# A change to a kernel

A Trainium2 kernel in Tile. Each change is traced through the code before it is run; then its result is given, and at the end why.

## The inputs

From the reference program:

~~~python
D_MODEL = 1024
BATCH = 1
SEQ = 256
DEPTH = 1
W_MIX = 1024
N_BRANCH = 3
W_A = W_MIX
H_A = 4
DH_A = W_A // H_A
MLSTM_CHUNK = 64
QK_CONV = 4
W_B = W_MIX
CONF_K = 31
W_C = W_MIX
H_C = 8
DH_C = W_C // H_C
G_C = 2
HPG_C = H_C // G_C
KV_W = G_C * DH_C
CMP_LEN = 32
CMP_STRIDE = 16
CMP_HIDDEN = 256
SLC_LEN = 64
N_SLC = 16
WINDOW = 512
NSA_QBLOCK = 64
NEG = -1e30
IN_SPLITS = (W_A, W_A, W_A, W_A, W_A, H_A, H_A,
             W_B, W_B, W_B,
             W_C, KV_W, KV_W, KV_W, KV_W, KV_W, KV_W, 3 * H_C, W_C,
             N_BRANCH * D_MODEL)
N_IN = sum(IN_SPLITS)
F_GATE_OFFSET = 5 * W_A + H_A
kernel_name = 'hybrid_mlstm_conformer_nsa_trunk'
_first_inputs = setup_inputs
_narrow_inputs = setup_inputs
~~~

The reference program's inputs, by name, type and shape:

~~~text
x: float32 [1, 256, 1024]
c: float32 [1, 1024]
w_ada: float32 [1, 1024, 3072]
b_ada: float32 [1, 3072]
norm_pre: float32 [1, 1024]
norm_post: float32 [1, 1024]
w_in: float32 [1, 1024, 14880]
b_in: float32 [1, 14880]
mlstm_conv_w: float32 [1, 4, 2048]
mlstm_conv_b: float32 [1, 2048]
mlstm_norm: float32 [1, 1024]
conf_dw_w: float32 [1, 31, 1024]
conf_dw_b: float32 [1, 1024]
conf_ln_g: float32 [1, 1024]
conf_ln_b: float32 [1, 1024]
nsa_cmp_pe: float32 [1, 2, 32, 128]
nsa_cmp_w1: float32 [1, 2, 4096, 256]
nsa_cmp_w2: float32 [1, 2, 256, 128]
w_branch: float32 [1, 3, 1024, 1024]
w_out: float32 [1, 1024, 1024]
~~~

## The kernel

This version passes the check below. Parts that the changes do not touch are left out, as marked.

~~~python
import collections
from contextlib import ExitStack
import numpy as np
import concourse.bass as bass
import concourse.tile as tile
from concourse import mybir
from concourse._compat import with_exitstack
from concourse.masks import make_identity
F32 = mybir.dt.float32
F32R = mybir.dt.float32r
AF = mybir.ActivationFunctionType
OP = mybir.AluOpType
AX = mybir.AxisListType
S = 256
D = 1024
KT = D // 128
H_A = 4
H_C = 8
CONF_K = 31
QK_CONV = 4
N_ADA = 3 * D
SIZES = dict(aq=1024, ak=1024, av=1024, ao=1024, az=1024, ai=4, af=4, ba=1024, bb=1024, bz=1024,
             cq=1024, ckc=256, cvc=256, cks=256, cvs=256, ckw=256, cvw=256, cg=24, cz=1024, mg=3072)
OFF = {}
# ... lines 25 to 28 left out
N_IN = _o
VROW = ("av", "cv", "az", "ao", "mg")
COLS = dict(av=("av",), cv=("cvs", "cvw"), az=("az",), ao=("ao",), mg=("mg",))
ORDER = [(n, 0) for n in ("ckc", "cvc", "cks", "ckw")] + [("cv", 0), ("cv", 1)] + [("cq", i) for i in range(4)]
# ... lines 33 to 40 left out
GROUP = {ng: i for i, ng in enumerate(ORDER)}
AI, AFG, CG, N_MISC = 0, 4, 8, 32
VB_MG = 1024 + 512 + N_MISC
VB_AZ = VB_MG + 3 * D
VB_AO = VB_AZ + D
PAR = {}
# ... lines 47 to 52 left out
NPAR = _c
NEARLY = 56
CATCH = 7
BRANCHES = ((2, "c"), (0, "a"), (1, "b"))
AHEAD = {2: ((0, 1), ()), 0: ((0,), (1,)), 1: ((0, 1), ())}
HEAT = (10, 0)
LEAD = 2
BANKS = dict(mm=3, sd=3, ml=2)
BIG, MID = 10, 3
RAWS, HIS, LOS = 4, 3, 3
GAP = 600.0
SLACK = 250.0
BACKLOG = 1500.0
ROOM = dict(act=900.0, dve=900.0)
class Loom:
    HOP = {"pe": 250.0, "act": 130.0, "dve": 150.0, "dma": 0.0}
    OWN = {"pe": 0.0, "act": 140.0, "dve": 125.0, "dma": 0.0}
# ... lines 70 to 83 left out
    def alloc(self, tile, tag, bufs):
        ring = self.rings.setdefault(tag, dict(free=[0.0] * bufs, live=collections.deque()))
        if not ring["free"]:
            old = ring["live"].popleft()
            ring["free"].append(self.last.get(old, 0.0))
        self.floor[tile.tensor.name] = min(ring["free"])
        ring["free"].remove(min(ring["free"]))
        ring["live"].append(tile.tensor.name)
        return tile
    def drop(self, *tiles):
        for t in tiles:
            for ring in self.rings.values():
                if t.tensor.name in ring["live"]:
                    ring["live"].remove(t.tensor.name)
                    ring["free"].append(self.last.get(t.tensor.name, 0.0))
    def slot(self, tag, n=1):
        while tag in self.rings and len(self.rings[tag]["free"]) < n and not self.forcing:
            yield self.now() + 300
        if tag in self.rings and len(self.rings[tag]["free"]) >= n:
            yield sorted(self.rings[tag]["free"])[n - 1] + self.HOP["pe"]
    @staticmethod
    def span(ap):
        return ap.offset, ap.offset + sum(n_ * abs(s_) - abs(s_) for s_, n_ in list(ap.ap)[1:]) + 1
    def when(self, engine, ap):
        known = self.due.get(ap.tensor.name)
        if not known:
            return 0.0
        lo, hi = self.span(ap)
        t = 0.0
        for (a, b), (end, by) in known.items():
            if a < hi and lo < b:
                t = max(t, end + (self.HOP if by != engine else self.OWN)[engine])
        return t
    def until(self, engine, *aps):
        return max(self.when(engine, a) for a in aps) + (SLACK if engine == "pe" else 0.0)
    def done(self, engine, start, cost, outs, ins):
        for a in ins:
            start = max(start, self.when(engine, a))
# ... lines 122 to 138 left out
    def clocked(self, start, cost):
        w = int(start // 3413)
        while self.window < w:
            self.cold = self.busy < (0.9 if self.cold else 0.5) * 3413
            self.busy = 0.0
            self.window += 1
        self.busy += cost * (2 if self.cold else 1)
        return cost * (2 if self.cold else 1)
    @staticmethod
    def width(a):
        return int(np.prod(a.shape[1:]))
    def issue(self, engine, op, fn, args, kw):
        inst = self.pin(fn(*args, **kw))
        named = dict(kw)
# ... lines 153 to 178 left out
    def load(self, queue, dst, src):
        self.pin(queue.dma_start(dst, src))
        bytes_ = 128 * 4 * self.width(dst) if dst.shape[0] == 128 else 0
        start = max(self.free["dma"], self.floor.get(dst.tensor.name, 0.0) + 1270)
        self.free["dma"] = end = self.done("dma", start, bytes_ / 400, [dst], [])
        self.due[dst.tensor.name][self.span(dst)] = (end + 900, "dma")
    def room(self, engine):
        return self.free[engine] - ROOM[engine]
    def now(self):
        return self.free["pe"]
    def weave(self):
        while True:
            full = self.free["dve"] > self.now() + BACKLOG
            task = next((t for t in self.tasks if t[0] <= self.now() and not (full and t[3] == 3)), None)
            if task is None:
                break
            self.step(task)
        while self.fill and self.free["dve"] < self.now() + GAP:
            self.step(self.fill[0])
            if self.fill[0][2]:
                self.fill.pop(0)
    def step(self, task):
        try:
            task[0] = next(task[1])
        except StopIteration:
            task[2] = True
            if task in self.tasks:
                self.tasks.remove(task)
    def spawn(self, gen, rank=2):
        task = [0.0, gen, False, rank]
        i = next((i for i, t in enumerate(self.tasks) if t[3] > rank or (t[3] == rank == 1)), len(self.tasks))
        self.tasks.insert(i, task)
        return task
    def need(self, task):
        self.forcing += 1
        while not task[2]:
            self.step(task)
        self.forcing -= 1
    def calm(self, engine, ap):
        yield self.until(engine, ap)
        while self.run and not self.forcing:
            yield self.now() + 300
    def after(self, *tasks):
        for t in tasks:
            while not t[2]:
                if self.forcing:
                    self.need(t)
                else:
                    yield self.now() + 300
class Line:
    def __init__(self, loom, engine, name):
        self.loom, self.engine, self.name = loom, engine, name
    def __getattr__(self, op):
        fn = getattr(self.engine, op)
        return lambda *args, **kw: self.loom.issue(self.name, op, fn, args, kw)
@with_exitstack
def trunk(ctx: ExitStack, tc, xtok, wada, wave0, wgrp, wmisc, w1, wbr, wout, par, vbias, out):
    nc = tc.nc
    const = ctx.enter_context(tc.tile_pool(name="const", bufs=1))
    mid = ctx.enter_context(tc.tile_pool(name="mid", bufs=MID))
    vrow = ctx.enter_context(tc.tile_pool(name="vrow", bufs=2))
    raws = ctx.enter_context(tc.tile_pool(name="raws", bufs=RAWS))
    his = ctx.enter_context(tc.tile_pool(name="his", bufs=HIS))
    los = ctx.enter_context(tc.tile_pool(name="los", bufs=LOS))
    big = ctx.enter_context(tc.tile_pool(name="big", bufs=BIG))
    work = ctx.enter_context(tc.tile_pool(name="work", bufs=2))
    dram = ctx.enter_context(tc.tile_pool(name="dram", bufs=1, space=bass.MemoryType.DRAM))
    psum = ctx.enter_context(tc.tile_pool(name="psum", bufs=4, space=bass.MemoryType.PSUM))
# ... lines 247 to 250 left out
    def bigt(name, dt=F32, shape=None):
        return big.tile(shape or [128, KT, S], dt, name=name, tag="big")
    def midt(name, shape):
        return mid.tile(shape, F32, name=name, tag="mid")
    def vbt(name):
        return vrow.tile([128, D], F32, name=name, tag="vb")
    def bank(name, kind="mm"):
        return loom.alloc(psum.tile([128, 512], F32, name=name, tag=kind, bufs=BANKS[kind]), kind, BANKS[kind])
    def ringt(pool_, shape, name, tag, bufs, dt=F32):
        return loom.alloc(pool_.tile(shape, dt, name=name, tag=tag, bufs=bufs), tag, bufs)
    def rawt(shape, name):
        return ringt(raws, shape, name, "raw", RAWS)
    def mm(o, l, r, start, stop, **kw):
        return pe.matmul(o, l, r, start=start, stop=stop, **kw)
    def flip(o, a):
        return pe.transpose(o, a, ident)
    ones = const.tile([128, 128], F32, name="ones")
    pool.memset(ones, 1.0)
    eps = const.tile([128, 1], F32, name="eps")
    pool.memset(eps, 1e-6)
    warm = const.tile([128, 1], F32, name="warm")
    def heat(n):
        ps = bank("ps_heat")
        for _ in range(n):
            mm(ps[:, 0:128], ones, ones, True, True)
        drop(ps)
    x_sb = bigt("x_sb", shape=[128, 2, D])
    p_sb = const.tile([128, NPAR], F32, name="p_sb")
# ... lines 279 to 283 left out
    def pc(name, i=0, n=1):
        return p_sb[:, PAR[name] + i:PAR[name] + i + n]
    ident = const.tile([128, 128], F32, name="ident")
    make_identity(nc, ident)
    cb = const.tile([128, D], F32, name="cb")
    def causal(o, rows_ge_cols, fill):
        pool.affine_select(out=o, in_=o, compare_op=OP.is_ge, fill=fill, base=0,
                           pattern=[[-1, 128]] if rows_ge_cols else [[1, 128]],
                           channel_multiplier=1 if rows_ge_cols else -1)
    upper = const.tile([128, 128], F32, name="upper")
    pool.memset(upper, 1.0)
    causal(upper, False, 0.0)
    m_dec = const.tile([128, S], F32, name="m_dec")
    pool.memset(m_dec, 0.0)
    causal(m_dec[:, 0:128], False, 1e30)
    msk0 = const.tile([128, 272], F32, name="msk0")
    msk1 = const.tile([128, 528], F32, name="msk1")
# ... lines 301 to 304 left out
    keep = const.tile([128, 2, 16], F32, name="keep")
    pool.memset(keep, 1.0)
    for m, b, f in ((msk0[:, 256:272], 0, -1e30), (msk1[:, 384:400], 1, -1e30),
                    (keep[:, 0], 0, 0.0), (keep[:, 1], 1, 0.0)):
        pool.affine_select(out=m, in_=m, compare_op=OP.is_ge, fill=f, base=128 * b - 31,
                           pattern=[[-16, 16]], channel_multiplier=1)
    def split(raw, hi, lo):
        yield until("act", raw)
        act.copy(hi, raw)
        yield until("dve", hi)
        dve.tensor_tensor(lo, raw, hi, op=OP.subtract)
    order = []
    vb_a = {}
    def load_vb_a(n):
        vb_a[n] = vbt("vb_" + n)
        at = VB_AZ if n == "az" else VB_AO
        loom.load(nc.sync, vb_a[n], vbias[:, at:at + D].broadcast_to([128, D]))
# ... lines 322 to 327 left out
    def load_vb(b):
        vb_mg[b] = vbt("vb_mg")
        loom.load(nc.sync, vb_mg[b], vbias[:, VB_MG + D * b:VB_MG + D * b + D].broadcast_to([128, D]))
    for b, _ in BRANCHES:
        order.append(lambda b=b: load_vb(b))
# ... lines 333 to 336 left out
    vb_kv = const.tile([128, 512 + N_MISC], F32, name="vb_kv")
    wm = work.tile([128, KT * N_MISC], F32, name="wm", tag="mv_")
# ... lines 339 to 367 left out
        hi = ringt(his, [128, 1024], "w_hi", "hi", HIS, F32R)
        lo = ringt(los, [128, 1024], "w_lo", "lo", LOS, F32R)
        def work_():
            yield from split(raw, hi, lo)
            if last:
                drop(raw)
                held[0] -= 1
                prefetch()
        ready.append((key, hi, lo, spawn(work_(), 0)))
    def part(name, *i):
        while (loads or halves) and len(ready) < 1 + LEAD:
            stage()
        key, hi, lo, task = ready.popleft()
        assert key == (name,) + i, (key, name, i)
        need(task)
        return hi, lo
    def rsqrt(v, r, t):
        dve.reciprocal(r, v)
        act.activation(r, r, AF.Sqrt)
        yield until("dve", r)
        dve.tensor_tensor(t, r, v, op=OP.mult)
        dve.scalar_tensor_tensor(t, t, -0.5, r, op0=OP.mult, op1=OP.mult)
        dve.scalar_tensor_tensor(r, t, 1.5, r, op0=OP.add, op1=OP.mult)
    def at_once(gen):
        for _ in gen:
            pass
    xn = bigt("xn")
    xnf = xn.rearrange("p k s -> p (k s)")
    ss, r, v = [work.tile([128, 2], F32, name=f"x{n}", bufs=1) for n in "srv"]
    rrow = const.tile([128, S], F32, name="rrow")
    def evac_late(i):
        act.mul(xn[:, 2 * i:2 * i + 2], ptr[i].rearrange("p (k s) -> p k s", k=2), -0.5)
        drop(ptr[i])
    def evac_x(i, j):
        dve.tensor_tensor(xn[:, 2 * i + j], ptr[i][:, S * j:S * j + S], rrow, op=OP.mult)
        if j:
            drop(ptr[i])
    ptr = [bank("ps_x", "ml")]
    ps_cb = [bank("ps_cb", "sd") for _ in range(2)]
    def flip_x(k, t):
        flip(ptr[k // 2][:, 256 * (k % 2) + 128 * t:256 * (k % 2) + 128 * t + 128], x_sb[:, t, 128 * k:128 * k + 128])
# ... lines 409 to 416 left out
    act.activation(r, ss, AF.Sqrt, bias=eps, scale=1.0 / D)
# ... lines 418 to 431 left out
    adac = const.tile([128, 24], F32, name="adac")
    def ada_dot(row, j):
        return dve.scalar_tensor_tensor(row, row, 1.0, cb, op0=OP.mult, op1=OP.mult, accum_out=adac[:, j:j + 1])
# ... lines 435 to 437 left out
    acol = const.tile([128, 8], F32, name="acol")
    bcol = const.tile([128, 8], F32, name="bcol")
# ... lines 440 to 454 left out
        hi = [ringt(his, [128, 1024], "w_hi", "hi", HIS, F32R) for _ in range(2)]
        lo = [ringt(los, [128, 1024], "w_lo", "lo", LOS, F32R) for _ in range(2)]
# ... lines 457 to 462 left out
            def scale_mm(js):
                for j in js:
                    mm(ps_a[:, 0:128], raw[:, 0, 128 * j:128 * j + 128], pc("c", j).broadcast_to([128, 128]),
                       j == 0, j == KT - 1)
# ... lines 467 to 521 left out
        def w0(f, j, w, x, start, stop):
            c = (f % 4) * 256 + j * 128
            mm(banks[f][:, j * S:(j + 1) * S], w[f // 4][:, c:c + 128], x[:, k], start, stop, skip_group_check=True)
# ... lines 525 to 533 left out
    gather4 = const.tile([128, 32], F32, name="gather4")
# ... lines 535 to 538 left out
    def u_gen():
        for f in range(8):
            sg = ringt(work, [128, S], "sg", "t256", 2)
            act.activation(sg, banks[f][:, S:2 * S], AF.Sigmoid, bias=pc("b_bb", f))
            yield until("dve", sg) if f > 2 else 0.0
            dve.scalar_tensor_tensor(u[:, f, 1:], banks[f][:, 0:S], pc("b_ba", f), sg, op0=OP.add, op1=OP.mult)
            drop(banks[f], sg)
            if f > 2:
                yield loom.now()
# ... lines 548 to 553 left out
    for i in range(3):
        a = gather4 if i else ident[:, 0:32]
        dve.tensor_tensor(gather4, a, ident[:, 32 * i + 32:32 * i + 64], op=OP.add)
    def feat(o, hi, lo, x_hi, x_lo):
        for k in range(KT):
            w = hi[:, k * 128:k * 128 + 128]
            mm(o, w, x_hi[:, k], k == 0, False)
            mm(o, w, x_lo[:, k], False, False)
            if k % 2 == 1:
                weave()
        for k in range(KT):
            mm(o, lo[:, k * 128:k * 128 + 128], x_hi[:, k], False, k == KT - 1)
            if k % 4 == 3:
                weave()
    def group_feat(name, i, evac):
        g = GROUP[name, i]
        for j in range(2):
            hi, lo = part("wgrp", g)
            ps = bank("ps_f")
            feat(ps[:, 0:S], hi, lo, h_hi, h_lo)
            evac(2 * i + j, ps[:, 0:S], pc("b_in", 2 * g + j))
# ... lines 575 to 591 left out
    def group_tok(name, c, evac):
        tok(lambda i: ("wgrp", GROUP[name, 2 * c + i]), h_hi, h_lo, evac)
    def evac_fn(dst, fn=AF.Identity):
        def f(t, ps, b):
            act.activation(dst(t), ps, fn, bias=b)
        return f
# ... lines 598 to 612 left out
    def conv_gen():
        for f in range(0, 8, 2):
            if f == 2:
                need(g_u)
            yield from dwconv([u[:, f], u[:, f + 1]], lambda e: u[:, f + e, 1:], CONF_K,
                              lambda j, e: pc("cw", j * 8 + f + e), lambda e: pc("cb", f + e), "acc")
    def fold(a):
        dve.tensor_tensor(a[:, 0:2], a[:, 0:2], a[:, 2:4], op=OP.add)
        dve.tensor_tensor(a[:, 0], a[:, 0], a[:, 1], op=OP.add)
    def lnorm_gen():
# ... lines 623 to 649 left out
        v, r, n = [work.tile([128, 2], F32, name=f"rc{i}", bufs=1) for i in range(3)]
# ... lines 651 to 667 left out
    def conf_tail(y_hi, y_lo):
        for h in range(2):
            yield until("act", u[:, 4 * h + 3, 1:])
            for k in range(4 * h, 4 * h + 4):
                act.activation(u[:, k, 1:], u[:, k, 1:], AF.Silu, bias=pc("lnb", k), scale=pc("lng", k))
            for k in range(4 * h, 4 * h + 4, 2):
                yield until("dve", u[:, k + 1, 1:])
                dve.tensor_tensor(zb[:, k:k + 2], zb[:, k:k + 2], u[:, k:k + 2, 1:], op=OP.mult)
                yield from ysplit(zb, y_hi, y_lo, k)
    def ysplit(y, y_hi, y_lo, k):
        yield until("act", y[:, k:k + 2])
        act.copy(y_hi[:, k:k + 2], y[:, k:k + 2])
        yield until("dve", y_hi[:, k:k + 2])
        dve.tensor_tensor(y_lo[:, k:k + 2], y[:, k:k + 2], y_hi[:, k:k + 2], op=OP.subtract)
    def raw_slot():
        held[1] += 1
        while held[0] + held[1] > RAWS:
            yield loom.now() + 300
    def raw_free(raw):
        drop(raw)
        held[1] -= 1
        prefetch()
    def gate_gen():
# ... lines 691 to 699 left out
        gp = const.tile([128, 8], F32, name="gp")
# ... lines 701 to 706 left out
        grow = const.tile([8, 128], F32, name="grow")
# ... lines 708 to 710 left out
        scratch = dram.tile([8, 128], F32, name="scratch")
# ... lines 712 to 715 left out
    kk = [const.tile([128, 528], F32, name=f"kk{g}") for g in range(2)]
    vtok = midt("vtok", [128, 2, 2, 256])
    vcmp = [const.tile([128, 128], F32R, name=f"vcmp{g}") for g in range(2)]
    for g in range(2):
        pool.memset(vcmp[g].bitcast(F32), 0.0)
    def cmp_gen(j):
# ... lines 722 to 728 left out
        def load(c):
            w = rawt([128, 8, 256], "w1_raw")
            loom.load(nc.sync, w, w1[4 * j + c])
            return w
# ... lines 733 to 753 left out
        hid = work.tile([128, 64], F32, name="hid", tag="hid")
# ... lines 755 to 758 left out
        t = work.tile([128, 64], F32, name="gt", tag="gt")
# ... lines 760 to 763 left out
        act.activation(t, t, AF.Tanh, scale=0.7978845608028654)
# ... lines 765 to 792 left out
    def cmp_both():
        yield from cmp_gen(1)
        yield from cmp_gen(0)
    tokm = const.tile([128, 2, N_MISC], F32, name="tokm")
    gsig = const.tile([128, 2, 24], F32, name="gsig")
    acols = const.tile([128, 2, 4], F32, name="acols")
    thr = const.tile([128, 2, 4], F32, name="thr")
    mrow = const.tile([128, S], F32, name="mrow")
    pool.memset(mrow, 0.0)
    mspread = midt("mspread", [128, 4 * S])
    def misc_gen():
# ... lines 804 to 806 left out
        for k in range(KT):
            q = k % 4
            mm(ps[32 * q:32 * q + 32, 0:S], wm[:, N_MISC * k:N_MISC * k + N_MISC], h_f[:, k], k < 4, k >= 4,
               tile_position=(0, 32 * q), skip_group_check=True)
        parts_ = ringt(work, [128, S], "parts_", "mu", 1)
        yield until("act", ps)
        act.copy(parts_, ps[:, 0:S])
        drop(ps)
        yield until("pe", parts_)
        yield from loom.slot("ml")
        ps = bank("ps_m", "ml")
        for t in range(2):
            mm(ps[:, N_MISC * t:N_MISC * t + N_MISC], parts_[:, 128 * t:128 * t + 128], gather4, True, True)
        yield until("dve", ps)
        dve.tensor_tensor(tokm, ps[:, 0:2 * N_MISC].rearrange("p (t n) -> p t n", t=2),
                          vb_kv[:, None, 512:].broadcast_to([128, 2, N_MISC]), op=OP.add)
        drop(ps)
        yield until("act", tokm)
# ... lines 825 to 828 left out
        def small(name):
            return work.tile([128, 2, 4], F32, name=name, tag=name, bufs=1)
# ... lines 831 to 835 left out
        r = small("lf_r")
        dve.tensor_scalar(r, e, 2.0, None, op0=OP.add)
        dve.reciprocal(r, r)
        s = small("lf_s")
# ... lines 840 to 842 left out
        p = small("lf_p")
        dve.tensor_scalar(p, z, 1.0 / 15, None, op0=OP.mult)
        for c in (13, 11, 9, 7, 5, 3):
            dve.scalar_tensor_tensor(p, p, 1.0 / c, z, op0=OP.add, op1=OP.mult)
        dve.scalar_tensor_tensor(p, p, 1.0, s, op0=OP.add, op1=OP.mult)
        lf = small("lf")
        dve.tensor_scalar(lf, fg, 0.0, None, op0=OP.min)
        dve.scalar_tensor_tensor(lf, p, -2.0, lf, op0=OP.mult, op1=OP.add)
        yield until("pe", lf)
        yield from loom.slot("ml")
        ps = bank("ps_b", "ml")
        mm(ps[:, 0:4], upper, lf[:, 0], True, True)
        mm(ps[:, 4:8], ones, lf[:, 0], True, False)
        mm(ps[:, 4:8], upper, lf[:, 1], False, True)
        bc = small("bcum")
        yield until("dve", ps)
# ... lines 859 to 861 left out
        yield until("pe", acols)
        yield from loom.slot("ml")
        ps = bank("ps_r", "ml")
        for t in range(2):
            flip(ps[0:4, 128 * t:128 * t + 128], acols[:, t])
        cm = [ringt(work, [4, 128 + S], f"cm{i}", "pre", 2) for i in range(2)]
        for i in range(2):
            pool.memset(cm[i][:, 0:128], 0.0)
        yield until("dve", ps)
        dve.tensor_scalar(cm[0][:, 128:], ps[0:4, 0:S], 0.0, None, op0=OP.max)
        drop(ps)
        for i, sh in enumerate((1, 2, 4, 8, 16, 32, 64, 128)):
            a, b = cm[i % 2], cm[1 - i % 2]
            o = mrow[0:4, :] if sh == 128 else b[:, 128:]
            dve.tensor_tensor(o, a[:, 128:], a[:, 128 - sh:128 - sh + S], op=OP.max)
            yield loom.now() + 300
        scratch = dram.tile([4, S], F32, name="mscr")
        loom.load(nc.sync, scratch, mrow[0:4, :])
        yield until("pe", mrow)
        yield from loom.slot("ml")
        ps = bank("ps_mt", "ml")
        for t in range(2):
            flip(ps[:, 128 * t:128 * t + 128], mrow[:, 128 * t:128 * t + 128])
# ... lines 885 to 888 left out
        yield until("act", thr)
        act.activation(thr, thr, AF.Exp, scale=-1.0)
        yield loom.now() + 4000
        loom.load(nc.sync, mspread, scratch.rearrange("h s -> (h s)")[None, :].broadcast_to([128, 4 * S]))
    SC = 128.0 ** -0.5
    def nsa_gen(qs, oc, ptc):
        for g in range(2):
            for t in range(2):
                pm = bigt("pm", shape=[128, 4, 528])
                mx = work.tile([128, 3, 4], F32, name="mx", tag="mx")
                def two(ap):
                    w = ap[:, 256:384]
                    return bass.AP(tensor=w.tensor, offset=w.offset, ap=[list(w.ap[0]), [144, 2], [1, 128]])
                def segments(ap):
                    if t == 0:
                        return [ap[:, 256:272], ap[:, 0:128], ap[:, 128:256]]
                    return [ap[:, 384:400], ap[:, 0:256], two(ap)]
                segs = [[], [], []]
                msk = segments(msk1 if t else msk0)
                def score(j):
                    q = qs[:, 4 * g + j, 128 * t:128 * t + 128]
                    ps = bank("ps_s", "sd")
                    if t == 0:
                        mm(ps[:, 0:272], q, kk[g][:, 128:400], True, True)
                        return segments(ps)
                    mm(ps[:, 0:256], q, kk[g][:, 0:256], True, True)
                    ps2 = bank("ps_s", "sd")
                    mm(ps2[:, 0:272], q, kk[g][:, 256:528], True, True)
                    w = ps2[:, 0:128]
                    return [ps2[:, 128:144], ps[:, 0:256],
                            bass.AP(tensor=w.tensor, offset=w.offset, ap=[list(w.ap[0]), [144, 2], [1, 128]])]
                yield from loom.slot("sd", 2)
                srcs = [score(0)]
                for j in range(4):
                    if t == 0 and j < 3:
                        yield from loom.slot("sd")
                        srcs.append(score(j + 1))
                    src = srcs.pop(0)
                    dst = segments(pm[:, j])
                    for i in (1, 2, 0):
                        segs[i].append(dst[i])
                        yield max(until("dve", src[i]), loom.room("dve"))
                        dve.tensor_tensor_reduce(dst[i], src[i], msk[i], scale=1.0, scalar=-1e30, op0=OP.add,
                                                 op1=OP.max, accum_out=mx[:, i, j:j + 1])
                    drop(*src)
                    if t == 1 and j < 3:
                        yield from loom.slot("sd", 2)
                        srcs.append(score(j + 1))
                dve.tensor_scalar(mx, mx, -SC, None, op0=OP.mult)
                sm = work.tile([128, 3, 4], F32, name="sm", tag="sm")
                yield until("act", mx)
                loom.run = True
                for j in range(4):
                    for i in range(3):
                        yield loom.room("act")
                        act.activation(segs[i][j], segs[i][j], AF.Exp, bias=mx[:, i, j:j + 1], scale=SC,
                                       accum_out=sm[:, i, j:j + 1])
                pc_ = pm[:, :, 256:272] if t == 0 else pm[:, :, 384:400]
                loom.run = False
                yield until("dve", sm, pm)
                dve.tensor_tensor(pc_, pc_, keep[:, t, None, :].broadcast_to([128, 4, 16]), op=OP.mult)
                dve.tensor_reduce(sm[:, 0], pc_, axis=AX.X, op=OP.add)
                dve.tensor_scalar(sm, sm, 1e-30, None, op0=OP.max)
                dve.reciprocal(sm, sm)
                dve.tensor_tensor(sm, sm, gsig[:, t, 12 * g:12 * g + 12].rearrange("p (j i) -> p i j", i=3), op=OP.mult)
# ... lines 954 to 960 left out
                for i in range(3):
                    z = sm[:, i, :, None] if len(full[i].shape) == 3 else sm[:, i, :, None, None]
                    dve.tensor_tensor(full[i], full[i], z.broadcast_to(list(full[i].shape)), op=OP.mult)
                    yield loom.room("dve")
# ... lines 965 to 988 left out
                ops = yield from flips(*blocks[0])
                for b in range(len(blocks) + 1):
                    v, p_t = ops
                    if b + 1 < len(blocks):
                        ops = yield from flips(*blocks[b + 1])
                    else:
                        ops = last
                    yield until("pe", p_t)
                    if b == 0:
                        yield from loom.slot("sd")
                        po = bank("ps_o", "sd")
                    mm(po, v, p_t, b == 0, b == len(blocks))
                yield until("act", po)
                act.copy(oc[:, 4 * g:4 * g + 4, 128 * t:128 * t + 128], po.rearrange("p (j q) -> p j q", j=4))
                drop(po)
    def qk_gen(pre, dst, e0, *deps):
        yield from loom.after(*deps)
        yield until("act", pre)
        yield from dwconv([pre[:, 0], pre[:, 1]], lambda e: dst[:, e], QK_CONV,
                          lambda j, e: pc("qkw", 16 * j + e0 + e), lambda e: pc("qkb", e0 + e), "qacc")
        drop(pre)
        yield from loom.calm("act", dst)
        act.activation(dst, dst, AF.Silu)
    st = work.tile([128, 4, 2, 6], F32, name="st", tag="st", bufs=1)
    mv = work.tile([128, 4, 2, 2], F32, name="mv", tag="mv", bufs=1)
    dab = work.tile([128, 4, 2], F32, name="dab", tag="dab", bufs=1)
    def weigh_gen(h, mq, mk, w, *deps):
        yield from loom.after(*deps)
        yield until("pe", mq, mk)
        yield from loom.slot("ml")
        ps = bank("ps_qk", "ml")
        for i in range(2):
            mm(ps[:, 0:256], mk[:, i, 0:128], mq[:, i], i == 0, i == 1)
# ... lines 1022 to 1029 left out
        yield until("act", w)
        act.activation(w, w, AF.Exp, scale=-1.0)
        yield until("dve", w)
        dve.scalar_tensor_tensor(w, ps[:, 0:384], 1.0 / 16, w, op0=OP.mult, op1=OP.mult)
        drop(ps)
    def head_gen(h, w, v, num, *deps):
        yield from loom.after(*deps)
        yield until("pe", w, v)
        for t in range(2):
            yield from loom.slot("ml")
            pn = bank("ps_n", "ml")
            for s in range(t + 1):
                c = 128 * t if s == 0 else 256
# ... lines 1043 to 1050 left out
    def hnorm_gen(num, ga):
        f = work.tile([128, 4, 2], F32, name="hf_", tag="hf_", bufs=1)
        v2 = work.tile([128, 4, 2], F32, name="hv_", tag="hv_", bufs=1)
# ... lines 1054 to 1056 left out
        dve.tensor_tensor(v2, v2, mv[:, :, :, 1], op=OP.mult)
        dve.tensor_scalar(v2, v2, 1e-5, None, op0=OP.add)
        v3 = work.tile([128, 4, 2], F32, name="hw_", tag="hw_", bufs=1)
        v4 = work.tile([128, 4, 2], F32, name="hx_", tag="hx_", bufs=1)
        yield from rsqrt(v2, v3, v4)
        dve.tensor_tensor(f, f, v3, op=OP.mult)
        nb = work.tile([128, 4, 2], F32, name="hb_", tag="hb_", bufs=1)
        dve.scalar_tensor_tensor(nb, mv[:, :, :, 0], -1.0, f, op0=OP.mult, op1=OP.mult)
        yield until("act", nb)
        for h in range(4):
            for t in range(2):
                hn = num[:, 2 * h + t]
                act.activation(hn, hn, AF.Identity, scale=f[:, h, t:t + 1], bias=nb[:, h, t:t + 1])
            hn = num[:, 2 * h:2 * h + 2]
            yield until("dve", hn)
            dve.tensor_tensor(hn, hn, ga[:, :, 256 * h:256 * h + 256], op=OP.mult)
    def hsplit_gen(num, y_hi, y_lo):
        for h in range(4):
            yield until("pe", num[:, 2 * h:2 * h + 2])
            yield from loom.slot("ml")
            pt = bank("ps_ht", "ml")
            for t in range(2):
                for i in range(2):
                    flip(pt[:, 256 * i + 128 * t:256 * i + 128 * t + 128], num[:, 2 * h + t, 128 * i:128 * i + 128])
            yield until("act", pt)
            for i in range(2):
                act.mul(y_hi[:, 2 * h + i], pt[:, 256 * i:256 * i + 256], pc("anorm", 2 * h + i))
            yield until("dve", y_hi[:, 2 * h:2 * h + 2])
            for i in range(2):
                dve.scalar_tensor_tensor(y_lo[:, 2 * h + i], pt[:, 256 * i:256 * i + 256], pc("anorm", 2 * h + i),
                                         y_hi[:, 2 * h + i], op0=OP.mult, op1=OP.subtract)
            drop(pt)
    g_conv = [0.0, conv_gen(), False]
    loom.fill.append(g_conv)
    for j, n in enumerate(("ckc", "cvc")):
        group_feat(n, 0, evac_fn(lambda t, j=j: ckv[:, j, t]))
    g_cmp = spawn(cmp_both())
    g_misc = spawn(misc_gen())
    def evac_kk(slc):
        o = (128, 0) if slc else (256, 400)
        def f(t, ps, b):
            for i in range(2):
                act.activation(kk[t][:, o[i]:o[i] + 128], ps[:, 128 * i:128 * i + 128], AF.Identity, bias=b)
        return f
    for n, ev in (("cks", evac_kk(True)), ("ckw", evac_kk(False))):
        group_feat(n, 0, ev)
    group_tok("cv", 0, lambda t, ps: dve.tensor_tensor(vtok[:, t].rearrange("p a b -> p (a b)"), ps, vb_kv[:, 0:512],
# ... lines 1104 to 1108 left out
    ptc = const.tile([128, 512], F32R, name="ptc")
    pool.memset(ptc.bitcast(F32), 0.0)
    def nsa_all():
        yield from loom.after(g_cmp, g_misc)
        yield until("pe", *kk)
        yield from nsa_gen(qs, oc, ptc)
    g_nsa = spawn(nsa_all())
    g_head, g_w = [], []
    def silu_gen(h, *deps):
        yield from loom.after(*deps)
        for z in [zb[:, 2 * h:2 * h + 2]] + ([ga[:, t, 256 * h - 256:256 * h + 256] for t in range(2)] if h % 2 else []):
            if h < 3:
                yield from loom.calm("act", z)
            act.activation(z, z, AF.Silu)
# ... lines 1123 to 1126 left out
    for h in range(4):
        qk = work.tile([128, 4, S], F32, name="qk")
        deps = g_head[-1:]
        for e0, n in ((0, "aq"), (8, "ak")):
            pre = ringt(work, [128, 2, 1 + S], "pre", "pre", 2)
            pool.memset(pre[:, :, 0:1], 0.0)
            group_feat(n, h, evac_fn(lambda t: pre[:, t % 2, 1:]))
            deps.append(spawn(qk_gen(pre, qk[:, e0 // 4:e0 // 4 + 2], e0 + 2 * h, *deps[-1:]), 1))
        if h:
            g_silu.append(spawn(silu_gen(h - 1, deps[-1]), 1))
        w = work.tile([128, 384], F32, name="wt", tag="wt", bufs=1)
        g_w.append(spawn(weigh_gen(h, qk[:, 0:2], qk[:, 2:4], w, *deps), 1))
        if h % 2 == 0:
            v2 = work.tile([128, 2, 2, 257], F32, name="mv_")
            pool.memset(v2[:, :, :, 256:257], 1.0)
            def evac_av(t, ps):
                dve.tensor_tensor(v2[:, :, t, 0:256], ps.rearrange("p (a b) -> p a b", a=2),
                                  vb_av[:, 256 * h:256 * h + 512].rearrange("p (a b) -> p a b", a=2), op=OP.add)
            group_tok("av", h // 2, evac_av)
        g_head.append(spawn(head_gen(h, w, v2[:, h % 2], num, g_w[-1]), 1))
        if h % 2:
            def evac_az(t, ps):
                w_ = slice(256 * h - 256, 256 * h + 256)
                dve.tensor_tensor(ga[:, t, w_], ps, vb_a["az"][:, w_], op=OP.add)
            group_tok("az", h // 2, evac_az)
        group_feat("bz", h, evac_fn(lambda t: zb[:, t]))
        for t in deps:
            need(t)
    g_silu.append(spawn(silu_gen(3, g_w[-1]), 1))
    def gated(s, y, *deps):
        yield from loom.after(*deps)
        yield until("dve", s)
        dve.tensor_tensor(y, y, s, op=OP.mult)
        drop(s)
    late_ = []
    def evac_cz(t, ps, b):
        if len(late_) > 1:
            need(late_[-2])
        s = ringt(work, [128, S], "sz", "t256", 2)
        act.activation(s, ps, AF.Silu, bias=b)
        late_.append(spawn(gated(s, oc[:, t]), 1))
    def ao_gate(s, y):
        yield until("act", s)
        act.activation(s, s, AF.Sigmoid)
        yield from gated(s, y, *g_silu)
    for c in range(2):
        sao = midt("sao", [128, 2, 512])
        def evac_ao(t, ps):
            w_ = slice(512 * c, 512 * c + 512)
            dve.tensor_tensor(sao[:, t], ps, vb_a["ao"][:, w_], op=OP.add)
            late_.append(spawn(ao_gate(sao[:, t], ga[:, t, w_]), 1))
        group_tok("ao", c, evac_ao)
    need(g_nsa)
    yc_hi, yc_lo = bigt("yc_hi", F32R), bigt("yc_lo", F32R)
    def split_c():
        for k in range(0, KT, 2):
            while len(late_) < 6 + k:
                yield loom.now() + 300
            yield from loom.after(*late_[4 + k:6 + k])
            yield from ysplit(oc, yc_hi, yc_lo, k)
    g_c = spawn(split_c(), 1)
    for i in range(4):
        group_feat("cz", i, evac_cz)
    gprow = midt("gprow", [128, D])
    need(g_head[-1])
    for t in late_:
        need(t)
    ysides = {}
    def branch_a():
        yield from hnorm_gen(num, ga)
        y_hi, y_lo = bigt("ya_hi", F32R), bigt("ya_lo", F32R)
        ysides["a"] = y_hi, y_lo
        yield from hsplit_gen(num, y_hi, y_lo)
    c_done = [0.0, None, False]
    def branch_b():
        yield from loom.after(g_conv)
        yield from lnorm_gen()
        yield from loom.after(c_done)
        y_hi, y_lo = bigt("yb_hi", F32R), bigt("yb_lo", F32R)
        ysides["b"] = y_hi, y_lo
        yield from conf_tail(y_hi, y_lo)
    def gate_late():
        yield from loom.after(g_b)
        yield from gate_gen()
# ... lines 1211 to 1213 left out
    before = {2: [g_c], 0: [g_a], 1: [g_conv, g_b]}
    merged = bigt("merged", shape=[128, 2, D])
    gates, g_sig, lasts = {}, {}, []
    def sig(g):
        yield until("act", g)
        act.activation(g, g, AF.Sigmoid)
    def mix_gate(b, c):
        gs = loom.alloc(work.tile([128, 2, 512], F32, name="gs", tag="qk"), "gs", 2)
        gates[b, c] = gs
        def evac(t, ps):
            dve.tensor_tensor(gs[:, t], ps, vb_mg[b][:, 512 * c:512 * c + 512], op=OP.add)
            g_sig[b, c, t] = spawn(sig(gs[:, t]), 1)
        group_tok("mg", 2 * b + c, evac)
    def msplit(c):
        for f in range(4 * c, 4 * c + 4, 2):
            yield until("pe", *[merged[:, t, 128 * f:128 * f + 256] for t in range(2)])
            yield from loom.slot("sd")
            pt = bank("ps_mf", "sd")
            for i in range(2):
                for t in range(2):
                    flip(pt[:, 256 * i + 128 * t:256 * i + 128 * t + 128], merged[:, t, 128 * (f + i):128 * (f + i) + 128])
            q = pt.rearrange("p (a b) -> p a b", a=2)
            yield until("act", pt)
            act.copy(m_hi[:, f:f + 2], q)
            yield until("dve", m_hi[:, f:f + 2])
            dve.tensor_tensor(m_lo[:, f:f + 2], q, m_hi[:, f:f + 2], op=OP.subtract)
            drop(pt)
    for st_, (i, n) in enumerate(BRANCHES):
        for c in range(2):
            for q in AHEAD[i][c]:
                mix_gate(i, q)
            for g in before[i]:
                need(g)
            if st_ == 2 and c == 0:
                m_hi, m_lo = bigt("m_hi", F32R), bigt("m_lo", F32R)
            gs = gates[i, c]
            def evac_br(t, ps):
                need(g_sig[i, c, t])
                m = merged[:, t, 512 * c:512 * c + 512]
                if st_ == 0:
                    dve.tensor_tensor(m, ps, gs[:, t], op=OP.mult)
                else:
                    dve.tensor_tensor(gs[:, t], ps, gs[:, t], op=OP.mult)
                    dve.tensor_tensor(m, m, gs[:, t], op=OP.add)
            tok(lambda q: ("wbr", i, 2 * c + q), *ysides[n], evac_br)
            drop(gs)
            if st_ == 2:
                lasts.append(spawn(msplit(c), 1))
        c_done[2] = True
    need(g_gate)
    xt = bigt("xt")
    loom.load(nc.sync, xt.rearrange("p a b -> p (a b)"), xtok)
    po = [[bank(f"ps_out{t}{c}", "ml" if t else "sd") for c in range(2)] for t in range(2)]
    parts = []
    def out_mm(t, c, f):
        hi, lo = parts[f]
        ts = slice(128 * t, 128 * t + 128)
        w = slice(512 * c, 512 * c + 512)
        mm(po[t][c], m_hi[:, f, ts], hi[:, w], f == 0, False)
        mm(po[t][c], m_hi[:, f, ts], lo[:, w], False, False)
        mm(po[t][c], m_lo[:, f, ts], hi[:, w], False, f == KT - 1)
    tail = KT - 3
    for f in range(KT):
        parts.append(part("wout", f // 2))
        if f % 4 == 0:
            need(lasts[f // 4])
        if f < tail:
            for t in range(2):
                for c in range(2):
                    out_mm(t, c, f)
                    weave()
    act.activation(warm, warm, AF.Sqrt)
    xt = xt.rearrange("p a b -> p (a b)")
    rs, res = [], []
    def weigh(t, c):
        dve.tensor_tensor(res[t][:, c], po[t][c], gprow[:, 512 * c:512 * c + 512], op=OP.mult)
    def finish(t, c, n=1):
        m = 512 // n
        for i in range(n):
            o = res[t][:, c, m * i:m * i + m]
            at = 512 * c + m * i
            dve.scalar_tensor_tensor(o, o, rs[t], xt[:, D * t + at:D * t + at + m], op0=OP.mult, op1=OP.add)
            nc.sync.dma_start(out[128 * t:128 * t + 128, at:at + m], o)
    for t in range(2):
        for fs in (range(tail, KT - 1), range(KT - 1, KT)) if t == 0 else (range(tail, KT),):
            for c in range(2):
                for f in fs:
                    out_mm(t, c, f)
        r, v, n = [work.tile([128, 1], F32, name=f"o{x}", tag=f"o{x}") for x in "rvn"]
        ss = [work.tile([128, 1], F32, name=f"ss{c}", tag=f"ss{c}") for c in range(2)]
        rs.append(r)
        res.append(midt("res", [128, 2, 512]))
        for c in range(2):
            scr = work.tile([128, 512], F32, name="sqo", tag="p_t")
            act.activation(scr, po[t][c], AF.Square, accum_out=ss[c])
        weigh(t, 0)
        dve.tensor_scalar(ss[0], ss[0], 1.0 / D, 1e-6, op0=OP.mult, op1=OP.add)
        if t == 0:
            weigh(t, 1)
        else:
            finish(0, 1)
        act.activation(r, ss[1], AF.Sqrt, bias=ss[0], scale=1.0 / D)
        act.activation(v, ss[1], AF.Identity, bias=ss[0], scale=1.0 / D)
        if t == 1:
            weigh(t, 1)
        dve.reciprocal(r, r)
        dve.tensor_scalar(n, v, r, r, op0=OP.mult, op1=OP.mult)
        dve.scalar_tensor_tensor(r, n, -3.0, r, op0=OP.add, op1=OP.mult)
        finish(t, 0)
    finish(1, 1, 2)
def pack(x, c, w_ada, b_ada, norm_pre, norm_post, w_in, b_in, mlstm_conv_w, mlstm_conv_b, mlstm_norm, conf_dw_w,
         conf_dw_b, conf_ln_g, conf_ln_b, nsa_cmp_pe, nsa_cmp_w1, nsa_cmp_w2, w_branch, w_out):
    def arr(a):
        return np.asarray(a)
    def cc(a):
        return np.ascontiguousarray(a)
    x = arr(x)[0]
    w_in, b_in = arr(w_in)[0], arr(b_in)[0]
    def ktiles(w):
        k, n = w.shape
        return w.reshape(k // 128, 128, n).transpose(1, 0, 2).reshape(128, -1)
    def cols(v):
        return v.reshape(-1, 128).T
    a = {}
    a["xtok"] = cc(x.reshape(2, 128, D).transpose(1, 0, 2).reshape(128, 2 * D))
    wa = arr(w_ada)[0].T.reshape(3, 8, 128, D)
    pairs = [np.stack([wa[1, k], wa[0, k]], 1) for k in range(8)]
    pairs[0] = np.stack([ktiles(wa[1, 0].T), wa[0, 0]], 1)
    pairs += [np.stack([wa[2, k], wa[2, k + 1]], 1) for k in range(0, 8, 2)]
    a["wada"] = cc(np.stack(pairs))
    o = OFF["ba"], OFF["bb"]
    w0 = np.stack([w_in[:, o[0]:o[0] + 1024].reshape(D, 8, 128), w_in[:, o[1]:o[1] + 1024].reshape(D, 8, 128)], 2)
    a["wave0"] = cc(w0.reshape(8, 128, 2048))
    def group(n, i):
        if n in VROW:
            w = np.concatenate([w_in[:, OFF[m]:OFF[m] + SIZES[m]] for m in COLS[n]], 1)
            return ktiles(w[512 * (i % 2):512 * (i % 2) + 512, 512 * (i // 2):512 * (i // 2) + 512])
        w = ktiles(w_in[:, OFF[n] + 256 * i:OFF[n] + 256 * i + 256])
        return w.reshape(128, 8, 2, 128).transpose(0, 2, 1, 3).reshape(128, 2048)
    a["wgrp"] = cc(np.stack([group(n, i) for n, i in ORDER]))
    wm = np.zeros((D, N_MISC), w_in.dtype)
    bm = np.zeros((N_MISC,), b_in.dtype)
    for at, n in ((AI, "ai"), (AFG, "af"), (CG, "cg")):
        wm[:, at:at + SIZES[n]] = w_in[:, OFF[n]:OFF[n] + SIZES[n]]
        bm[at:at + SIZES[n]] = b_in[OFF[n]:OFF[n] + SIZES[n]]
    a["wmisc"] = cc(ktiles(wm))
    w1 = arr(nsa_cmp_w1)[0].reshape(2, 4, 8, 128, 256).transpose(0, 1, 3, 2, 4)
    a["w1"] = cc(w1.reshape(8, 128, 8, 256))
    wb = arr(w_branch)[0].reshape(3, 2, 4, 128, 2, 512).transpose(0, 4, 1, 3, 2, 5)
    a["wbr"] = cc(wb.reshape(3, 4, 128, 2048))
    wo = arr(w_out)[0].reshape(4, 2, 128, D).transpose(0, 2, 1, 3)
    a["wout"] = cc(wo.reshape(4, 128, 2 * D))
    p = np.zeros((128, NPAR), b_in.dtype)
    def put(name, v):
        p[:, PAR[name]:PAR[name] + v.shape[1]] = v
# ... lines 1369 to 1390 left out
def kernel(**inputs):
    import concourse.bacc as _bacc
    from concourse.bass_utils import run_bass_kernel_spmd as _run
    arrays = pack(**inputs)
    nc = _bacc.Bacc("TRN2", target_bir_lowering=False, num_devices=1, dynamic_dma_scratch_size=1024)
    args = [nc.dram_tensor(f"in_{n}_dram", a.shape, mybir.dt.from_np(a.dtype), kind="ExternalInput").ap()
            for n, a in arrays.items()]
    args.append(nc.dram_tensor("out_0_dram", (S, D), F32, kind="ExternalOutput").ap())
    with tile.TileContext(nc) as tc:
        trunk(tc, *args)
    r = _run(nc, [{f"in_{n}_dram": a for n, a in arrays.items()}], core_ids=[0])
    return r.results[0]["out_0_dram"].reshape(1, S, D)
~~~

## The check

Each version is built for the chip and then run in the instruction-level simulator with its race detector on. The run must end, and the outputs must be finite and agree with the reference within bounds. A version can fail by a data race, a semaphore race, a deadlock, NaN or inf, wrong values, a read of memory that it has not written, or a refusal by the build. The simulator fills memory that was never written with NaN and refuses most reads of bytes that still belong to an earlier tile. Tile gives a tile its slot at its first write; tiles of one tag take their slots in the order in which the code first writes them, while other ready work may be reordered; a deadlock over slots is found when the kernel is built. The race detector takes semaphore waits and drains, with what follows from them, as order. Queue order serves between TensorE's matmuls and transposes, except in the row-tile case below; on another engine it does not order a compute instruction's write after an earlier compute instruction's read, whatever the distance. It also counts as data races, when nothing orders them, two engines on one PSUM bank and 32-partition quadrant, reads included; two matmuls from different row tiles of one tiling mode into one bank and quadrant; and two Pool instructions in which different Q7 cores both read or both write the same 16 partitions, the cores being counted from each operand's start partition. A wait on an engine's compute instruction covers its earlier compute instructions. Most reads of SBUF or PSUM bytes last written under another tensor's name are refused, padding included.

## Change 1, to the kernel above

~~~diff
--- before.py
+++ after.py
@@ -1287,12 +1287,12 @@
     rs, res = [], []
     def weigh(t, c):
         dve.tensor_tensor(res[t][:, c], po[t][c], gprow[:, 512 * c:512 * c + 512], op=OP.mult)
-    def finish(t, c, n=1):
+    def finish(t, c, n=1, parts_=None, engine=dve):
         m = 512 // n
-        for i in range(n):
+        for i in parts_ or range(n):
             o = res[t][:, c, m * i:m * i + m]
             at = 512 * c + m * i
-            dve.scalar_tensor_tensor(o, o, rs[t], xt[:, D * t + at:D * t + at + m], op0=OP.mult, op1=OP.add)
+            engine.scalar_tensor_tensor(o, o, rs[t], xt[:, D * t + at:D * t + at + m], op0=OP.mult, op1=OP.add)
             nc.sync.dma_start(out[128 * t:128 * t + 128, at:at + m], o)
     for t in range(2):
         for fs in (range(tail, KT - 1), range(KT - 1, KT)) if t == 0 else (range(tail, KT),):
@@ -1319,7 +1319,10 @@
         dve.reciprocal(r, r)
         dve.tensor_scalar(n, v, r, r, op0=OP.mult, op1=OP.mult)
         dve.scalar_tensor_tensor(r, n, -3.0, r, op0=OP.add, op1=OP.mult)
-        finish(t, 0)
+        if t == 0:
+            finish(t, 0)
+    finish(1, 0, 2, (1,), pool)
+    finish(1, 0, 2, (0,))
     finish(1, 1, 2)
 def pack(x, c, w_ada, b_ada, norm_pre, norm_post, w_in, b_in, mlstm_conv_w, mlstm_conv_b, mlstm_norm, conf_dw_w,
          conf_dw_b, conf_ln_g, conf_ln_b, nsa_cmp_pe, nsa_cmp_w1, nsa_cmp_w2, w_branch, w_out):
~~~

### Trace

1. The diff, hunk by hunk.
   - `finish` gains `parts_=None` and `engine=dve`. The loop becomes `for i in parts_ or range(n)`, and the `scalar_tensor_tensor` goes through `engine`. It touches `res[t]` (tag "mid"), `rs[t]` (tag "or"), `xt` (tag "big") and DRAM `out`.
   - In the final loop, `finish(t, 0)` runs only for `t == 0`.
   - After the loop come `finish(1, 0, 2, (1,), pool)` and `finish(1, 0, 2, (0,))`, ahead of the old `finish(1, 1, 2)`. No tile, bank or tag is added.

2. Does every call cover the right columns exactly once? The trips by hand:
   - t=0: `finish(0, 0)` has n=1 and m=512. `None or range(1)` gives i=0, so `out[0:128, 0:512]`.
   - t=1: `finish(0, 1)` gives `out[0:128, 512:1024]`.
   - After the loop, `(1,)` is truthy: m=256, i=1, at=256, so `out[128:256, 256:512]` from `res[1][:, 0, 256:512]`.
   - `(0,)` is a non-empty tuple and so truthy as well: i=0, at=0, so `out[128:256, 0:256]`.
   - `finish(1, 1, 2)` gives i=0,1 and at=512,768.
   
   All 1024 columns of both row halves are written once. The indices close.

3. Are the slices of `xt` right? `xt` was rebound to the flat [128, 2048] view before `finish` is called. For the Pool part, D*1+256 = 1280 to 1536; for the DVE part, 1024 to 1280. Both match [128, 256], the shape of `o`, and stay inside the row.

4. Do the names resolve? The default `engine=dve` is evaluated at the `def`, and `dve` is used long before it. `pool` carries `pool.memset(ones, 1.0)` and `pool.affine_select(...)`, so it is the Pool handle; its assignment is in the left-out lines 247 to 250. `ringt` names its parameter `pool_`, so nothing rebinds `pool`. The new `parts_` is local to `finish` and is separate from both the list `parts` and the tile in `misc_gen`.

5. Is the Pool operation legal in its memory? `o` comes from `midt("res", ...)`, in SBUF. `rs[1]` is a `work` tile [128, 1], in SBUF. `xt` is `bigt`, in SBUF. The PSUM operand `po[t][c]` is read only by `weigh`, which stays on `dve`, and by ScalarE. So the rule that GpSimd cannot touch PSUM (the Trainium skill, PSUM — Partial Sum Buffer) is kept. All operands are fp32 and start at partition 0. The Trainium skill does not say whether `scalar_tensor_tensor` in particular is offered on GpSimd; it describes elementwise add, multiply and two-input streams there, and no printed line refuses it. This stays as a residual risk.

6. Who writes what Pool reads? `weigh(1, 0)` on DVE writes `res[1][:, 0]`, covering columns 256 to 512. `r` is last written by `dve.scalar_tensor_tensor(r, n, -3.0, r, ...)` in the t=1 trip, before the call in program order. `xt` comes from `loom.load(nc.sync, ...)`. These are now cross-engine or DMA edges. All three are tile accesses traced per instruction and given semaphore waits, with none hand-made. The reads are ordered after the writes and find written bytes.

7. Can Pool and DVE race on one tile? Pool reads and writes `res[1][:, 0, 256:512]`; DVE then works on `[:, 0, 0:256]` and `[:, 1, ...]`. The byte ranges are disjoint. `rs[1]` and `xt` are only read by both. The shared SBUF port delays one engine and changes no data. Each store reads only the `o` of its own trip, so the first store waits on the Pool instruction.

8. Is Pool itself ordered with its neighbours? Earlier Pool work nearby is `pool.memset(v2[:, :, :, 256:257], 1.0)` and `pool.memset(pre[:, :, 0:1], 0.0)`, on other tiles and far back. The new instruction updates in place on each core's own partitions, starting at 0, so no two cores share a 16-partition block.

9. Does skipping `finish(1, 0)` inside the loop lose a wait or move a slot? Nothing is allocated after the t=1 `res` and `r`, and no tile is dropped. "or" has bufs 2 with one tile per t, so `rs[0]` and `rs[1]` both live. `mid` keeps its order of first writes. No slot cycle arises.

10. Does the scheduling model mind a raw engine? `Loom.HOP` has no Pool key, and `issue` and `pin` are partly left out. Existing Pool calls of the same handle write to tiles that the loom tracks, such as `pre`. The subsequent `finish(1, 0, 2, (0,))` goes through `dve` with its usual argument form. `done` calls `when` with the "dve" key only. No yield depends on Pool.

11. Do the numbers agree? The operation is (res * r) + xt in fp32 either way. `rs[1]` is final before both halves, so at most rounding differs.

12. Weighing: the split covers every column once and adds no allocation. The riskiest new access is Pool's read of `res[1][:, 0, 256:512]` and `rs[1]` written by DVE; it is closed by the tracked write in `weigh(1, 0)` and the last write of `r`. A refusal of the op on Pool is the only remaining doubt. The forecast is that the version passes.

Verdict before the run: it passes the check (chance of passing: 88 in 100).

### Result

The version was refused by the build.

~~~text
ValueError: I-5154: Engine Pool is invalid for TensorScalarPtr instruction. Must be DVE. A scalar_tensor_tensor runs only on the Vector engine (DVE), and the compiler refuses the program. Use nc.vector.scalar_tensor_tensor
  line 1403, in kernel: trunk(tc, *args)
  line 1324, in trunk: finish(1, 0, 2, (1,), pool)
  line 1295, in finish: engine.scalar_tensor_tensor(o, o, rs[t], xt[:, D * t + at:D * t + at + m], op0=OP.mult, op1=OP.add)
~~~

## Trying a fix

Step 5 already left this fault open as its residual risk, a refusal of the operation on Pool. I-5154 settles it: the call at line 1324, `finish(1, 0, 2, (1,), pool)`, makes line 1295 issue `scalar_tensor_tensor` on Pool, where TensorScalarPtr must be DVE. Pool needs plain two-tensor operations instead.

~~~diff
--- before.py
+++ after.py
@@ -1293,5 +1293,9 @@
             o = res[t][:, c, m * i:m * i + m]
             at = 512 * c + m * i
-            engine.scalar_tensor_tensor(o, o, rs[t], xt[:, D * t + at:D * t + at + m], op0=OP.mult, op1=OP.add)
+            if engine is pool:
+                pool.tensor_tensor(o, o, rs[t][:, 0:1].broadcast_to([128, m]), op=OP.mult)
+                pool.tensor_tensor(o, o, xt[:, D * t + at:D * t + at + m], op=OP.add)
+            else:
+                engine.scalar_tensor_tensor(o, o, rs[t], xt[:, D * t + at:D * t + at + m], op0=OP.mult, op1=OP.add)
             nc.sync.dma_start(out[128 * t:128 * t + 128, at:at + m], o)
     for t in range(2):
~~~

Pool multiplies by a broadcast of `rs[1]`, then adds `xt`, so no TensorScalarPtr instruction reaches it. The add reads what the multiply wrote, an edge Tile tracks, and both start at partition 0, so each core keeps its own partitions. The store follows the add. No tile or slot is added. The remaining risk is a refusal of the zero-step broadcast operand on Pool, which looks small beside the existing broadcast uses on DVE. Chance of passing: 90 in 100.

The patched version passed the check.

The run confirms that Pool accepts both `tensor_tensor` operations, the zero-step broadcast of `rs[1]` included, and that the check finds no race and no wrong value; the patched version was not run on a chip. The patch cures the fault and keeps columns 0 to 512 of the second row half divided between Pool and DVE. It gives up the fused operation on Pool's part, which now takes two instructions. No other printed line hands Pool a `scalar_tensor_tensor`.

## Why change 1 failed

The deciding rule comes from the builder's message: a `scalar_tensor_tensor` is accepted on the Vector engine alone. Shapes, dtype, memory and index arithmetic play no part. Before the change these lines were protected because `finish` called `dve.scalar_tensor_tensor` by name, so no caller could choose another engine. The Trainium skill's GPSIMD Engine Reference treats `tensor_tensor` as a GPSIMD operation, and the run bears that out.

On a chip. The build refuses this version, so no program exists and nothing reaches a chip.

The trace in hindsight. Step 5 is the failing step. It inferred support for the fused form from elementwise add, multiply and two-input streams, and left the doubt as "a residual risk". Steps 6 to 8 went on as if the operation existed. Step 12 named a refusal on Pool as the only remaining doubt, yet called Pool's reads the riskiest part and forecast a pass. Operand memory was checked, while the pairing of operation and engine was assumed.

The printed code gave a warning. Before the change every printed `scalar_tensor_tensor` goes through `dve`, and the printed calls on `pool` are `memset` and `affine_select` only, so this pairing was new. That is evidence, not proof; the rule itself had to be known. The patched version passed with `tensor_tensor` on Pool, also a new pairing in the printed lines, so novelty alone decides nothing.

Step 9 says that nothing is allocated after the t=1 `res` and `r`. The `scr` tiles of tag "p_t" are, though before the moved calls. Step 10 says that `done` calls `when` with the "dve" key only; the printed line passes `engine`, whatever it is. Neither slip caused the refusal.

To carry over. When a change hands a different engine to a helper, check that the exact operation exists on that engine, not only that its operands are in legal memory. `scalar_tensor_tensor` is accepted on the Vector engine alone, though `tensor_tensor` also builds on Pool.
